# A change to a kernel

A Trainium2 kernel in raw Bass. Each change is traced through the code before it is run; then its result is given, and at the end why.

## The inputs

From the reference program:

~~~python
D_MODEL = 1024
BATCH = 1
SEQ = 512
DEPTH = 1
DEC_BATCH = 8
DEC_SEQ = 1
PAST_LEN = 4096
PAGE_SIZE = 128
HEAD_DIM = 64
W_MIX = D_MODEL
W_ATT = W_MIX // 2
W_MLSTM = W_MIX - W_ATT
H_ATT = W_ATT // HEAD_DIM
H_MLSTM = W_MLSTM // HEAD_DIM
DILATIONS = ((128, 1), (512, 4), (2048, 16))
MAX_WINDOW = 2048
ATT_BLOCK = 128
ROPE_THETA = 10000.0
CONV_W = 4
MLSTM_CHUNK = 64
PEER_HEADS = 8
PEER_NKEYS = 128
PEER_EXPERTS = PEER_NKEYS * PEER_NKEYS
PEER_DKEY = 256
PEER_TOPK = 16
PEER_BLOCK = 256
PROJ_SIZES = (W_ATT, W_ATT, W_ATT, 2 * W_MLSTM, W_MLSTM, 2 * H_MLSTM, W_MLSTM)
PROJ = sum(PROJ_SIZES)
EPS = 1e-6
NEG = -1e30
kernel_name = 'hymba_dilated_mlstm_peer_step'
_drawn_inputs = setup_inputs
def setup_inputs(seed: int = 0) -> dict:
    key = jax.random.key(seed)
    ks = jax.random.split(key, 24)
    f32 = jnp.float32
    def nrm(k, shape, scale):
        return scale * jax.random.normal(k, shape, f32)
    wb = min(MAX_WINDOW, PAST_LEN)
    forget_bias = jnp.linspace(3.0, 6.0, H_MLSTM, dtype=f32)
    b_gates = jnp.concatenate([nrm(ks[8], (DEPTH, H_MLSTM), 0.1),
                               forget_bias[None, :] + nrm(ks[9], (DEPTH, H_MLSTM), 0.1)], axis=-1)
    return {
        'x_prompt': nrm(ks[0], (BATCH, SEQ, D_MODEL), 1.0),
        'x_sample': nrm(ks[1], (DEC_BATCH, DEC_SEQ, D_MODEL), 1.0),
        'cache_attn_k': nrm(ks[2], (DEPTH, DEC_BATCH, wb, H_ATT, HEAD_DIM), 1.0),
        'cache_attn_v': nrm(ks[3], (DEPTH, DEC_BATCH, wb, H_ATT, HEAD_DIM), 1.0),
        'state_mlstm_C': nrm(ks[4], (DEPTH, DEC_BATCH, H_MLSTM, HEAD_DIM, HEAD_DIM), 0.1),
        'state_mlstm_n': nrm(ks[5], (DEPTH, DEC_BATCH, H_MLSTM, HEAD_DIM), 0.1),
        'state_mlstm_m': nrm(ks[6], (DEPTH, DEC_BATCH, H_MLSTM), 0.5),
        'state_mlstm_conv': nrm(ks[7], (DEPTH, DEC_BATCH, CONV_W - 1, 2 * W_MLSTM), 1.0),
        'norm1_g': 1.0 + nrm(ks[10], (DEPTH, D_MODEL), 0.02),
        'w_in': nrm(ks[11], (DEPTH, D_MODEL, PROJ), D_MODEL ** -0.5),
        'att_qnorm_g': 1.0 + nrm(ks[12], (DEPTH, HEAD_DIM), 0.02),
        'att_knorm_g': 1.0 + nrm(ks[13], (DEPTH, HEAD_DIM), 0.02),
        'b_gates': b_gates,
        'mlstm_conv_w': nrm(ks[14], (DEPTH, CONV_W, 2 * W_MLSTM), CONV_W ** -0.5),
        'mlstm_conv_b': nrm(ks[15], (DEPTH, 2 * W_MLSTM), 0.02),
        'mlstm_norm_g': 1.0 + nrm(ks[16], (DEPTH, W_MLSTM), 0.02),
        'w_out': nrm(ks[17], (DEPTH, W_MIX, D_MODEL), W_MIX ** -0.5),
        'norm2_g': 1.0 + nrm(ks[18], (DEPTH, D_MODEL), 0.02),
        'peer_w_query': nrm(ks[19], (DEPTH, D_MODEL, PEER_HEADS * PEER_DKEY), D_MODEL ** -0.5),
        'peer_qnorm_g': 1.0 + nrm(ks[20], (DEPTH, PEER_DKEY), 0.02),
        'peer_subkeys': nrm(ks[21], (DEPTH, PEER_HEADS, 2, PEER_NKEYS, PEER_DKEY // 2), (PEER_DKEY // 2) ** -0.5),
        'peer_u': nrm(ks[22], (DEPTH, PEER_EXPERTS, D_MODEL), D_MODEL ** -0.5),
        'peer_v': nrm(ks[23], (DEPTH, PEER_EXPERTS, D_MODEL), PEER_HEADS ** -0.5),
    }
def setup_inputs(seed=0):
    import zlib
    import numpy as np
    out = dict(_drawn_inputs(seed))
    spreads = {}
    factors = {'att_qnorm_g': 7.507,
     'att_knorm_g': 2.824,
     'mlstm_norm_g': 2.905,
     'norm2_g': 3.147,
     'peer_qnorm_g': 3.573}
    for name, (base, spread) in spreads.items():
        noise = np.random.default_rng([zlib.crc32(name.encode()), seed]).standard_normal(out[name].shape)
        drawn = base * np.exp(spread * noise) if base else spread * noise
        out[name] = jnp.asarray(drawn.astype(out[name].dtype))
    for name, factor in factors.items():
        out[name] = (out[name] * factor).astype(out[name].dtype)
    return out
~~~

## The kernel

This version passes the check below. Parts that the changes do not touch are left out, as marked.

~~~python
import math
import concourse.bass as bass
from concourse import mybir
F32 = mybir.dt.float32
BF16 = mybir.dt.bfloat16
U32 = mybir.dt.uint32
ALU = mybir.AluOpType
ACT = mybir.ActivationFunctionType
AX = mybir.AxisListType
P = 128
D = 1024
KT = D // P
SEQ = 512
DB = 8
NT = SEQ + DB
HALF = NT // 2
NPT = SEQ // P
NTT = NPT + 1
H = 8
DH = 64
WID = H * DH
CW = 4
TOPK = 16
NKEYS = 128
EPS = 1e-6
NEG = -1e30
LOWEST = -3.0e38
NCACHE = 2048
DIL = ((128, 1), (512, 4), (2048, 16))
GC = 4
NG = NKEYS // GC
TB = 32
NBLK = SEQ // TB
QUADS = TB // 4
NQUADS = SEQ // 4
NPAIRS = NQUADS // 2
PRING = 4
RING = 5
NSC = 16
ROWS = 4
AT_EXP = 21
AT_TABLES = 24
AT_GATES = 27
AT_V = 98
GATE_LAG = 2
AT_PREPARE = 112
AT_ROWS = 4
U_LOW_AT = {17: (0, 0), 18: (0, 2), 22: (1, 0), 23: (1, 2), 25: (2, 0), 26: (2, 2), 29: (3, 0), 30: (3, 2), 33: (4, 0), 34: (4, 2)}
C_IDENT, C_IOTA, C_MASK, C_CAUSAL, C_COS, C_SIN, C_SEL, C_SELH, C_COL, C_END = 0, 128, 256, 768, 896, 1056, 1216, 1224, 1232, 1296
P_G1, P_G2, P_GQN, P_CW, P_CB, P_GQ, P_GK, P_GM, P_BG8, P_M0, P_N0, P_END = (
    0, 8, 16, 18, 50, 58, 122, 186, 698, 700, 701, 768)
WGROUPS = ["mqk0", "mqk1", "q", "k", "v", "mv", "mo", "wo0", "wo1", "wq0", "wq1", "wq2", "wq3"]
def rows(i):
    return P if i < NPT else DB
def queries_before(h):
    if h == 0:
        return [(0, 0), (0, 1)]
    return ([(1, 0)] if h == 1 else []) + [(h, 1)] + ([(h + 1, 0)] if h + 1 < H else [])
# ... lines 59 to 88 left out
def trunk_and_peer(nc, I, O):
# ... lines 90 to 93 left out
    pa = nc.alloc_psum_tensor("psum", [P, 8, 512], F32)
# ... lines 95 to 97 left out
    def bank_of(key):
        return bank[place[key] % RING]
    def claim(eng, key):
        n = place[key]
        if n >= RING:
            eng.wait_ge(free[n % RING], n // RING)
        return bank[n % RING]
    def made(ins, key):
        ins.then_inc(full[place[key] % RING], 1)
    def arrived(eng, key):
        n = place[key]
        eng.wait_ge(full[n % RING], n // RING + 1)
        return bank[n % RING]
    def release(ins, key):
        ins.then_inc(free[place[key] % RING], 1)
    def emptied(eng, key):
        n = place[key]
        eng.wait_ge(free[n % RING], n // RING + 1)
    base = (nc.sbuf_base + 63) // 64 * 64
    def put(name, shape, dt, off):
        return nc.alloc_sbuf_tensor_at(name, shape, dt, offset=off)
    HT = KT * NT * 4
    a0 = base
    xT = put("xT", [P, KT, NT], F32, a0)
    hs0 = a0 + HT
    h_hi = put("h_hi", [P, KT, NT], BF16, hs0)
    h_lo = put("h_lo", [P, KT, NT], BF16, hs0 + HT // 2)
    ig, fx, lf, ax, lfm, cumB, nrow, mrow = [put(n, [H, NT], F32, hs0 + 2080 * k) for k, n in enumerate(
        ["ig", "fx", "lf", "ax", "lfm", "cumB", "nrow", "mrow"])]
    c0 = hs0 + HT
    tables = put("tables", [P, 4, SEQ], BF16, c0)
    s_int = put("s_int", [DB * H, 3, TOPK], U32, c0 + 4160)
    s_vrow = put("s_vrow", [DB * H, TOPK], U32, c0 + 4352)
    s_arow = put("s_arow", [DB * H, TOPK], U32, c0 + 4416)
    s_gate = put("s_gate", [DB * H, TOPK], F32, c0 + 4480)
    s_dots = put("s_dots", [DB * H, TOPK], F32, c0 + 4544)
    s_wts = put("s_wts", [DB * H, TOPK], F32, c0 + 4608)
    s_tmp = put("s_tmp", [DB * H, 2, TOPK], F32, c0 + 4672)
    s_who = put("s_who", [DB * H, 1], F32, c0 + 4800)
    s_junk = put("s_junk", [DB * H, DB], F32, c0 + 4864)
    ones_row = put("ones_row", [H, SEQ], F32, c0)
    arow = put("arow", [H, SEQ], F32, c0 + 2048)
    enm = put("enm", [H, SEQ], F32, c0 + 4096)
    sSc = put("sSc", [P, 3, DB, H], F32, c0 + 6144)
    PTs = put("PTs", [P, 192], F32, c0 + 6912)
    dP = put("dP", [64, H], F32, c0 + 7680)
    Pd = put("Pd", [DB, H], F32, c0 + 7712)
    k0 = c0 + 4 * NT * 4
    const = put("const", [P, C_END], F32, k0)
    par = put("par", [P, P_END], F32, k0 + C_END * 4)
# ... lines 148 to 153 left out
    ident = const[:, C_IDENT:C_IDENT + P]
    iota = const[:, C_IOTA:C_IOTA + P]
    column = const[:, C_COL:C_END].rearrange("p (b c) -> p b c", c=DB)
    maskt = const[:, C_MASK:C_MASK + SEQ]
# ... lines 158 to 172 left out
    SS = put("SS", [64, 385], F32, C0 + 14336)
# ... lines 174 to 176 left out
    qks = [put("qks0", [DB, WID], F32, C0 + 12288)]
    D0 = C0 + HT
    qkT = put("qkT", [P, KT, NT], F32, D0)
    mixT = put("mixT", [P, KT, NT], F32, D0)
    E0 = D0 + HT
    zq = put("zq", [P, NTT, WID], F32, E0)
    zk = put("zk", [P, NTT, WID], F32, E0 + 10240)
    atok = put("atok", [P, NPT, WID], F32, E0)
    dtok = zq[0:DB, NPT, :]
    ktok = put("ktok", [P, NPT, WID], F32, E0 + 10240)
    F0 = E0 + 20480
    zv = put("zv", [P, NTT, WID], F32, F0)
    Cst = put("Cst", [DH + 1, H, DH], F32, F0 + 4096)
# ... lines 190 to 200 left out
    OJ = [0, 512, 896, 1152]
# ... lines 202 to 217 left out
    assert X0 + 2048 <= nc.sbuf_usable_end, (X0 + 2048 - nc.sbuf_usable_end)
    vals = [put(f"vals{b}", [P, 2, TOPK], F32, E0 + 128 * b) for b in range(2)]
    ixs = [put(f"ixs{b}", [P, 2, TOPK], U32, E0 + 256 + 128 * b) for b in range(4)]
    CI = [put(f"CI{b}", [P, TOPK], U32, E0 + 768 + 64 * b) for b in range(2)]
    abu = put("abu", [P, 2, TOPK], U32, E0 + 896)
    abf = put("abf", [P, 2, TOPK], BF16, E0 + 1024)
    ranks16 = put("ranks16", [P, TOPK, TOPK], BF16, E0 + 1088)
    Ssb = [put(f"Ssb{b}", [P, 2, P], F32, G0 + 4096 + 1024 * b) for b in range(NSC)]
    rest = put("rest", [P, 2, P], F32, E0 + 4672)
    crest = put("crest", [P, TOPK * TOPK], F32, E0 + 5696)
    cand = put("cand", [P, TOPK, TOPK], F32, E0 + 6720)
    SC = put("SC", [P, NTT, P], F32, E0 + 7744)
    gt = put("gt", [P, NTT, P], F32, E0 + 10304)
    idx = put("idx", [P, NTT, 2, P], F32, E0 + 12864)
    M0 = F0 + 20480
    eq = [put(f"eq{b}", [P, 2, TOPK, TOPK], BF16, M0 + 1024 * b) for b in range(2)]
    ixf = put("ixf", [P, 2, TOPK], F32, M0 + 2048)
    picked = put("picked", [P, 2, TOPK, TOPK], F32, M0 + 2176)
    fold8 = put("fold8", [P, 2, 8, TOPK], F32, M0 + 4224)
    fold4 = put("fold4", [P, 2, 4, TOPK], F32, M0 + 5248)
    fold2 = put("fold2", [P, 2, 2, TOPK], F32, M0 + 5760)
    qz = put("qz", [P, 2, H, 64], F32, D0)
    qzsq = put("qzsq", [P, 2, H, 64], F32, D0 + 4096)
    u_raw = [put(f"u_raw{b}", [P, KT, GC * P], F32, W0 + 16384 * (1 - b)) for b in range(2)]
    u_hi = [put(f"u_hi{b}", [P, KT, GC * P], BF16, (F0, B0)[b]) for b in range(2)]
    u_lo = [put(f"u_lo{b}", [P, KT, GC * P], BF16, (D0 + 8192, B0 + 8192)[b]) for b in range(2)]
    act_f = [put(f"act_f{b}", [P, GC, NT], F32, C0 + 8320 * b) for b in range(2)]
    keys4 = put("keys4", [P, P, 4], BF16, D0)
    gateL = [put(f"gateL{b}", [P, 2, 2, P, 4], BF16, E0 + 4096 * b) for b in range(PRING)]
    oneL = [put(f"oneL{b}", [P, 2, P, 4], BF16, E0 + 16384 + 2048 * b) for b in range(2)]
    T0 = F0 + 8192
    stage = [put(f"stage{b}", [P, NKEYS, TB], F32, T0 + 16384 * b) for b in range(2)]
    oneR = [put(f"oneR{b}", [P, 2, P, 4], BF16, T0 + 32768 + 2048 * b) for b in range(PRING)]
    assert T0 + 32768 + 2048 * PRING <= W0
    v_raw = [put(f"v_raw{b}", [P, GC, D], F32, (T0, W0 + 16384)[b]) for b in range(2)]
    v_hi = [put(f"v_hi{b}", [P, GC, D], BF16, (T0 + 16384, W0)[b]) for b in range(2)]
    v_lo = [put(f"v_lo{b}", [P, GC, D], BF16, (T0 + 24576, W0 + 8192)[b]) for b in range(2)]
    a_in = [put(f"a_in{b}", [P, GC, SEQ], F32, (T0 + 32768, B0)[b]) for b in range(2)]
    g_in = [put(f"g_in{b}", [P, NBLK, GC, TB], F32, (E0, B0 + 8192)[b]) for b in range(2)]
    w_hi = [put(f"w_hi{b}", [P, GC, SEQ], BF16, (E0 + 8192, F0)[b]) for b in range(2)]
    w_lo = [put(f"w_lo{b}", [P, GC, SEQ], BF16, (E0 + 12288, F0 + 4096)[b]) for b in range(2)]
    w_f = [put(f"w_f{b}", [P, SEQ], F32, E0 + 16384 + 2048 * b) for b in range(2)]
    vrow = [put(f"vrow{b}", [DB * H, D], F32, C0 + 4096 * b) for b in range(ROWS)]
    upair = [pa[:, 2 * b:2 * b + 2, :] for b in range(2)]
    gbank = [pa[:, 4 + b, :] for b in range(4)]
    ybank = [pa[:, m, :] for m in range(KT)]
    def gate_parts(q):
        pair = pa[:, 4 + 2 * (q % 2):6 + 2 * (q % 2), :]
        return pair.rearrange("p j (t x e) -> p x e (j t)", t=2, x=2)
    d_qk = nc.dram_tensor("d_qk", (2, DB, WID), F32).ap()
    d_v = nc.dram_tensor("d_v", (DB, WID), F32).ap()
    d_g = nc.dram_tensor("d_g", (2, DB, H), F32).ap()
    d_new = nc.dram_tensor("d_new", (DB, H), F32).ap()
    d_h = nc.dram_tensor("d_h", (P, 32), F32).ap()
    d_gate = nc.dram_tensor("d_gate", (NBLK, P, NKEYS, TB), F32).ap()
    d_act = nc.dram_tensor("d_act", (NG, P, GC, SEQ), F32).ap()
    d_acts = nc.dram_tensor("d_acts", (NKEYS * P * DB, 1), F32).ap()
    v_rows = I["v"].rearrange("g p (c d) -> (g p c) d", d=D)
    def sems(names):
        return [sem(n) for n in names.split()]
    x_in = [sem(f"x_in{k}") for k in range(KT)]
    const_in, sel_in, wg_in, cst_in, sk_in = sems("const_in sel_in wg_in cst_in sk_in")
    w_in = [sem(f"w_in{b}") for b in range(2)]
    kv_in = [sem(f"kv_in{b}") for b in range(4)]
    dve, act_o, pool_o = sems("dve_order act_order pool_order")
    ones_set, sq_done, h_done, ax_done, ln_done, lf_done, m_done, enm_done = sems(
        "ones_set sq_done h_done ax_done ln_done lf_done m_done enm_done")
    conv_done, silu_done, kscaled, conv_out = sems("conv_done silu_done kscaled conv_out")
    rope_done, new_done, kp_out, vp_out, m_out = sems("rope_done new_done kp_out vp_out m_out")
    att_scored, att_exp, att_pv, att_out = sems("att_scored att_exp att_pv att_out")
    ml_diag, ml_exp, ml_wk, ml_normed, ml_norm = sems("ml_diag ml_exp ml_wk ml_normed ml_norm")
    scr_g, scr_qk, scr_v, scr_new, scr_h = sems("scr_g scr_qk scr_v scr_new scr_h")
    sml_in, ss_in, h4_in, c_in = sems("sml_in ss_in h4_in c_in")
    k_used, s_neg, s_exp, s_prob, v_weighted, v_used, d_summed = sems(
        "k_used s_neg s_exp s_prob v_weighted v_used decode_summed")
    ms_ready, ms_exp, ms_h, ms_C, ms_out, Cp_out = sems("ms_ready ms_exp ms_h ms_C ms_out Cp_out")
    sq2_done, h2_done, hhi_done, hs_done = sems("sq2_done h2_done hhi_done hs_done")
    g_sub, g_exp, tb_done, tb_high = sems("g_sub g_exp tb_done tb_high")
    qz_zero, s_used, rank_steps, one_hot, looked = sems("qz_zero scores_used rank_steps one_hot_ranks looked_up")
    keys_set, tb_made, tb_read, gl_one, gl_L, gl_R, gl_mm, gl_high, gl_ev = sems(
        "keys_set tb_made tb_read gl_one gl_L gl_R gl_mm gl_high gl_ev")
    g_stored, a_stored, as_stored = ([sem(f"{n}{b}") for b in range(2)] for n in ("g_stored", "a_stored", "as_stored"))
    u_in, v_in, gg_in, aa_in = ([sem(f"{n}{b}") for b in range(2)] for n in ("u_in", "v_in", "gg_in", "aa_in"))
    uhi_done, ulo_done, vhi_done, vlo_done = sems("uhi_done ulo_done vhi_done vlo_done")
    a_made, a_gelu, w_prod, whi_done, wlo_done, w_used, y_made, y_added = sems(
        "a_made a_gelu w_prod whi_done wlo_done w_used y_made y_added")
    s_steps, s_rows_set, dots_in, s_weighed, s_added, s_made, s_out = sems(
        "sample_steps sample_rows_set sample_dots_in sample_weighed sample_added sample_made sample_out")
    row_in = [sem(f"row_in{b}") for b in range(ROWS)]
    y_out = sem("y_out")
    CONV_OUT, KP_OUT, VP_OUT, MS_OUT, CP_OUT, SML_IN = 3 * 16, (NPT + 1) * 16, (NPT + 1) * 16, 3 * 16, 2 * 16, 9 * 16
    class Ordered:
        def __init__(self, eng, order):
            self.eng, self.order, self.count = eng, order, {}
        def __call__(self, ins, signal=None):
            s = signal or self.order
            self.count[s.name] = self.count.get(s.name, 0) + 1
            ins.then_inc(s, 1)
            self.eng.wait_ge(s, self.count[s.name])
        def release(self, ins, key):
            release(ins, key)
            emptied(self.eng, key)
    ATT = [(i, h) for i in range(NPT) for h in range(H)]
    UNITS = [(h, i, P) for h in range(H) for i in range(NPT)] + [(H, NPT, DB * H)]
    TILE = [(P, H * TOPK)] * NPT + [(DB * H, TOPK)]
    LASTS = {"mqk0": ("mqk", 3, 1), "mqk1": ("mqk", 7, 1), "wo0": ("wo", 3, 1), "wo1": ("wo", 7, 1)}
    LASTS.update({g: (g, NTT - 1) for g in ("q", "k", "v", "mo")}, mv=("mv", NPT - 1))
    LASTS.update({f"wq{g}": ("wq", 4 * g + 3, 1) for g in range(4)})
    def cache_slot(m):
        return m % 2 if m < DB else m % 4
    def cache_arrived(eng, m):
        loads = sum(cache_slot(n) == cache_slot(m) for n in range(m + 1))
        eng.wait_ge(kv_in[cache_slot(m)], 48 * loads)
        return kv[cache_slot(m)]
    def weights_arrived(eng, group):
        n = WGROUPS.index(group)
        eng.wait_ge(w_in[n % 2], 16 * (n // 2 + 1))
        return wr[n % 2]
    block = nc.Block()
    with nc.allow_non_contiguous_dma(reason="a few hundred small elements of the decode batch"), block as blk:
        @blk.sync
        def _(sp):
# ... lines 340 to 344 left out
            def load_weights(n):
                if n >= 2:
                    arrived(sp, LASTS[WGROUPS[n - 2]])
                sp.dma_start(wr[n % 2][:, :, :], I["w"][n]).then_inc(w_in[n % 2], 16)
            def load_cache(m):
                if 2 <= m < DB + 2:
                    sp.wait_ge(k_used, m - 1)
                elif m in (DB + 2, DB + 3):
                    arrived(sp, LASTS["mv"])
                elif m >= DB + 4:
                    sp.wait_ge(v_used, m - DB - 3)
                b, cache = m % DB, I["ck"] if m < DB else I["cv"]
                for g3, (_, dil) in enumerate(DIL):
                    sp.dma_start(kv[cache_slot(m)][:, g3, :],
                                 cache[b, NCACHE - P * dil:NCACHE:dil, :]).then_inc(kv_in[cache_slot(m)], 16)
# ... lines 360 to 382 left out
            def load_u(g):
                if g >= 2:
                    sp.wait_ge(ulo_done, 4 * (g - 1))
                sp.dma_start(u_raw[g % 2][:, :, :].rearrange("p k e -> p (k e)"), I["uT"][g]).then_inc(u_in[g % 2], 16)
            def store_activations(g):
                sp.wait_ge(a_gelu, GC * (g + 1))
                sp.dma_start(d_act[g], act_f[g % 2][:, :, 0:SEQ]).then_inc(a_stored[g % 2], 16)
                sp.dma_start(d_acts[GC * P * DB * g:GC * P * DB * (g + 1), :].rearrange("(c p b) o -> p c (b o)", p=P, b=DB),
                             act_f[g % 2][:, :, SEQ:NT]).then_inc(as_stored[g % 2], 16)
            def store_gates(n):
                sp.wait_ge(gl_ev, (n + 1) * QUADS)
                sp.dma_start(d_gate[n], stage[n % 2][:, :, :]).then_inc(g_stored[n % 2], 16)
            def load_v(g):
                if g >= 2:
                    sp.wait_ge(vlo_done, 4 * (g - 1))
                sp.dma_start(v_raw[g % 2][:, :, :].rearrange("p c d -> p (c d)"), I["v"][g]).then_inc(v_in[g % 2], 16)
            def load_activations(g):
                if g >= 2:
                    sp.wait_ge(w_prod, GC * (g - 1))
                sp.wait_ge(a_stored[g % 2], 16 * (g // 2 + 1))
                sp.dma_start(a_in[g % 2][:, :, :], d_act[g]).then_inc(aa_in[g % 2], 16)
            def load_gates(g):
                sp.dma_start(g_in[g % 2][:, :, :, :],
                             d_gate[:, :, GC * g:GC * (g + 1), :].rearrange("a p e t -> p a e t")).then_inc(gg_in[g % 2], 16)
# ... lines 407 to 440 left out
        def _(pool):
# ... lines 442 to 501 left out
            for u, (h, i, r) in enumerate(UNITS):
                P4 = lambda x: x.then_inc(pool_o, 1)
                pool.wait_ge(one_hot, u + 1)
                P4(pool.tensor_copy(ixf[0:r, :, :], ixs[u % 4][0:r, :, :]))
# ... lines 506 to 529 left out
        def _(act):
            A = act.activation
            def copy(key, dst, src):
                release(A(dst, src, ACT.Copy), key)
# ... lines 534 to 553 left out
            def mlstm_v(i):
                bk = arrived(act, ("mv", i))
                copy(("mv", i), mv1[0:rows(i), i, :, 0:DH], bk[0:rows(i), :].rearrange("p (h d) -> p h d", h=H))
            def output_gate(i):
                bk = arrived(act, ("mo", i))
                release(A(sgo[0:rows(i), i, :], bk[0:rows(i), :], ACT.Sigmoid), ("mo", i))
# ... lines 560 to 594 left out
            def decay(h):
# ... lines 596 to 605 left out
                for j in range(NPT):
                    ins = A(Dm[b][:, OJ[j]:OJ[j] + P], dm[:, j, :], ACT.Exp,
                            bias=st[:, 48 + j * H + h:49 + j * H + h])
                ins.then_inc(ml_exp, 1)
            emptied(act, ("aT",))
            act.wait_ge(att_out, NPT)
# ... lines 612 to 626 left out
            def queries(h, a):
                if h >= 2:
                    arrived(act, ("sc", h - 2, NPT - 1))
                m, gain = 2 * h + a, par[:, P_GQN + a:P_GQN + a + 1]
                for f in range(2):
                    bk = arrived(act, ("wq", m, f))
                    A(qg[h % 2][:, a, f * HALF:(f + 1) * HALF], bk[:, 0:HALF], ACT.Identity, scale=gain)
                    if f == 1:
                        A(qz[:, a, h, h:64:H], bk[:, HALF - DB:HALF], ACT.Identity, scale=gain)
                        A(qzsq[:, a, h, h:64:H], bk[:, HALF - DB:HALF], ACT.Square)
                    release(A(qsq[h % 2][:, a, f * HALF:(f + 1) * HALF], bk[:, 0:HALF], ACT.Square), ("wq", m, f))
            def scores_out(u):
                h, i, r = UNITS[u]
                bk = arrived(act, ("sc", h, i))
                if u >= NSC:
                    act.wait_ge(s_used, u - NSC + 1)
                col = i * H + h % H
                A(nv[0:r, col:col + 1], bk[0:r, 256:257], ACT.Copy)
                release(A(Ssb[u % NSC][0:r, :, :], bk[0:r, 0:256].rearrange("p (a n) -> p a n", a=2), ACT.Copy),
                        ("sc", h, i))
            def u_high(g):
                act.wait_ge(u_in[g % 2], (g // 2 + 1) * 16)
                if g >= 2:
                    act.wait_ge(a_made, (g - 1) * GC)
                for s in range(4):
                    A(u_hi[g % 2][:, 2 * s:2 * s + 2, :], u_raw[g % 2][:, 2 * s:2 * s + 2, :], ACT.Copy
                      ).then_inc(uhi_done, 1)
            def gelu(n):
                g, c = n // GC, n % GC
                act.wait_ge(a_made, n + 1)
                if c == 0 and g >= 2:
                    act.wait_ge(a_stored[g % 2], 16 * (g // 2))
                    act.wait_ge(as_stored[g % 2], 16 * (g // 2))
                A(act_f[g % 2][:, c, :].rearrange("p (f t) -> p f t", f=2), upair[n % 2][:, :, 0:HALF], ACT.Gelu
                  ).then_inc(a_gelu, 1)
            def evacuate(q):
                n = q // QUADS
                if q % QUADS == 0 and n >= 2:
                    act.wait_ge(g_stored[n % 2], 16 * (n // 2))
                act.wait_ge(gl_mm, q + 1)
                at = 4 * (q % QUADS)
                A(stage[n % 2][:, :, at:at + 4], gate_parts(q)[:, 0, :, :], ACT.Copy).then_inc(gl_high, 1)
            def v_high(g):
                act.wait_ge(v_in[g % 2], (g // 2 + 1) * 16)
                if g >= 2:
                    act.wait_ge(w_used, g - 1)
                for s in range(GC):
                    A(v_hi[g % 2][:, s, :], v_raw[g % 2][:, s, :], ACT.Copy).then_inc(vhi_done, 1)
            def w_high(n):
                g, c = n // GC, n % GC
                act.wait_ge(w_prod, n + 1)
                if g == 1 and c == 0:
                    act.wait_ge(a_made, NKEYS - GC)
                A(w_hi[g % 2][:, c, :], w_f[n % 2][:, :], ACT.Copy).then_inc(whi_done, 1)
# ... lines 681 to 717 left out
        def _(v):
            do = Ordered(v, dve)
            tt, ts, stt = v.tensor_tensor, v.tensor_scalar, v.scalar_tensor_tensor
            def inv_sqrt(y, x, t):
                do(ts(t.bitcast(U32), x.bitcast(U32), 1, None, ALU.logical_shift_right))
                do(ts(y.bitcast(U32), t.bitcast(U32), -1.0, float(0x5F3759DF), ALU.mult, ALU.add))
                for _ in range(3):
                    do(tt(t, y, y, ALU.mult))
                    do(stt(t, t, -0.5, x, ALU.mult, ALU.mult))
                    do(stt(y, t, 1.5, y, ALU.add, ALU.mult))
            def head_stat(src, tmp, i):
                r = rows(i)
                do(tt(tmp[0:r, :], src, src, ALU.mult))
                do(v.tensor_reduce(nv[0:r, i * H:(i + 1) * H], tmp[0:r, :].rearrange("p (h d) -> p h d", h=H),
                                   AX.X, ALU.add))
            def inv_rms(n):
                do(ts(nv, nv, 1.0 / n, EPS, ALU.mult, ALU.add))
                inv_sqrt(ny, nv, na)
# ... lines 736 to 865 left out
            def row_max(n):
                i, h = ATT[n]
                w = (i + 1) * P
                bk = arrived(v, ("S", i, h))
                if n >= 3:
                    v.wait_ge(att_exp, n - 2)
                release(v.tensor_tensor_reduce(Sb[n % 3][:, 0:w], bk[:, 0:w], maskt[:, 384 - i * P:SEQ], 1.0, -3e38,
                                               ALU.add, ALU.max, st[:, 312 + n % 3:313 + n % 3]), ("S", i, h))
            def minus_row_max(n):
                emptied(v, ("S", *ATT[n]))
                ts(st[:, 315 + n % 3:316 + n % 3], st[:, 312 + n % 3:313 + n % 3], -1.0, None, ALU.mult
                   ).then_inc(att_scored, 1)
            def divide(i):
                v.wait_ge(att_pv, H * (i + 1))
                l0 = 20 + 8 * (i % 2)
                do(v.reciprocal(st[:, 36:44], st[:, l0:l0 + 8]))
                do(tt(atok[:, i, :].rearrange("p (h d) -> p h d", h=H),
                      acc[i % 2][:, :].rearrange("p (h d) -> p h d", h=H),
                      st[:, 36:44].unsqueeze(2).to_broadcast([P, H, DH]), ALU.mult), att_out)
            def weigh_values(b):
                values = cache_arrived(v, DB + b)[:, :, :].rearrange("p g (h d) -> p g h d", h=H)
                probs = PTs[:, :].rearrange("p (g b h) -> p g b h", g=3, b=DB)[:, :, b, :]
                tt(values, values, probs.unsqueeze(3).to_broadcast([P, 3, H, DH]), ALU.mult).then_inc(v_weighted, 1)
            for n in range(2):
                row_max(n)
# ... lines 891 to 919 left out
            def diagonal(h):
                bk = arrived(v, ("nM", h))
                if h >= 1:
                    v.wait_ge(ml_exp, h)
                do(tt(dm[:, :, :], bk[:, :].rearrange("p (j t) -> p j t", j=NPT),
                      causal.unsqueeze(1).to_broadcast([P, NPT, P]), ALU.add), ml_diag)
# ... lines 926 to 990 left out
            for k in range(KT):
                v.wait_ge(hhi_done, k + 1)
                tt(h_lo[:, k, :], hT[:, k, :], h_hi[:, k, :], ALU.subtract).then_inc(hs_done, 1)
            v.wait_ge(Cp_out, CP_OUT)
            at = {}
            def step(name, ins):
                at[name] = len(at) + 1
                ins.then_inc(rank_steps, 1)
            def after(name):
                v.wait_ge(rank_steps, at[name])
            do(v.tensor_copy(ranks16[:, :, :], iota[:, 0:TOPK].unsqueeze(2).to_broadcast([P, TOPK, TOPK])))
            def picks_of(tensor, u):
                h, i, r = UNITS[u]
                return tensor[0:r, i, (h % H) * TOPK:(h % H + 1) * TOPK]
            def first8(u, a):
                r = UNITS[u][2]
                step(("first", u, a), v.max(vals[u % 2][0:r, a, 0:8], Ssb[u % NSC][0:r, a, :]))
            def index8(u, a):
                r = UNITS[u][2]
                after(("first", u, a))
                step(("index", u, a), v.max_index(ixs[u % 4][0:r, a, 0:8], vals[u % 2][0:r, a, 0:8],
                                                  Ssb[u % NSC][0:r, a, :]))
            def strike8(u, a):
                r = UNITS[u][2]
                ins = v.match_replace(rest[0:r, a, :], vals[u % 2][0:r, a, 0:8], Ssb[u % NSC][0:r, a, :], LOWEST)
                if a == 0:
                    step(("rest", u, a), ins)
                else:
                    ins.then_inc(s_used, 1)
            def second8(u, a):
                r = UNITS[u][2]
                if a == 0:
                    after(("rest", u, a))
                else:
                    v.wait_ge(s_used, u + 1)
                step(("second", u, a), v.max(vals[u % 2][0:r, a, 8:16], rest[0:r, a, :]))
            def index16(u, a):
                r = UNITS[u][2]
                after(("second", u, a))
                step(("index2", u, a), v.max_index(ixs[u % 4][0:r, a, 8:16], vals[u % 2][0:r, a, 8:16],
                                                   rest[0:r, a, :]))
            def sums(u):
                r = UNITS[u][2]
                after(("second", u, 1))
                step(("sums", u), tt(cand[0:r, :, :], vals[u % 2][0:r, 0, :].unsqueeze(2).to_broadcast([r, TOPK, TOPK]),
                                     vals[u % 2][0:r, 1, :].unsqueeze(1).to_broadcast([r, TOPK, TOPK]), ALU.add))
            def flat(u):
                return cand[0:UNITS[u][2], :, :].rearrange("p a b -> p (a b)")
            def sum_first8(u):
                after(("sums", u))
                step(("sum first", u), v.max(picks_of(SC, u)[:, 0:8], flat(u)))
            def sum_strike8(u):
                after(("sum first", u))
                step(("sum rest", u), v.match_replace(crest[0:UNITS[u][2], :], picks_of(SC, u)[:, 0:8], flat(u), LOWEST))
            def sum_index8(u):
                step(("sum index", u), v.max_index(CI[u % 2][0:UNITS[u][2], 0:8], picks_of(SC, u)[:, 0:8], flat(u)))
            def sum_second8(u):
                after(("sum rest", u))
                step(("sum second", u), v.max(picks_of(SC, u)[:, 8:16], crest[0:UNITS[u][2], :]))
            def sum_index16(u):
                after(("sum second", u))
                step(("sum index2", u), v.max_index(CI[u % 2][0:UNITS[u][2], 8:16], picks_of(SC, u)[:, 8:16],
                                                    crest[0:UNITS[u][2], :]))
            def rank_halves(u):
                r = UNITS[u][2]
                after(("sum index2", u))
                step(("rank1", u), ts(abu[0:r, 0, :], CI[u % 2][0:r, :], 4, None, ALU.logical_shift_right))
                step(("rank2", u), ts(abu[0:r, 1, :], CI[u % 2][0:r, :], 15, None, ALU.bitwise_and))
            def rank_copy(u):
                r = UNITS[u][2]
                after(("rank2", u))
                step(("ranks", u), v.tensor_copy(abf[0:r, :, :], abu[0:r, :, :]))
            def rank_rows(u):
                r = UNITS[u][2]
                after(("ranks", u))
                if u >= 2:
                    v.wait_ge(looked, u - 1)
                tt(eq[u % 2][0:r, :, :, :], abf[0:r, :, :].unsqueeze(2).to_broadcast([r, 2, TOPK, TOPK]),
                   ranks16[0:r, :, :].unsqueeze(1).to_broadcast([r, 2, TOPK, TOPK]), ALU.is_equal).then_inc(one_hot, 1)
            def u_low(g, s):
                v.wait_ge(uhi_done, g * 4 + s + 1)
                tt(u_lo[g % 2][:, 2 * s:2 * s + 2, :], u_raw[g % 2][:, 2 * s:2 * s + 2, :],
                   u_hi[g % 2][:, 2 * s:2 * s + 2, :], ALU.subtract).then_inc(ulo_done, 1)
            for u in range(len(UNITS) + 2):
                a, c, d = u < len(UNITS), 0 <= u - 1 < len(UNITS), 0 <= u - 2
# ... lines 1076 to 1116 left out
            def by_head(tensor, i):
                r, n = TILE[i]
                return tensor[0:r, i, 0:n].rearrange("p (h k) -> p h k", k=TOPK)
            def per_head(stat, i):
                r, n = TILE[i]
                return stat[0:r, i * H:i * H + n // TOPK].unsqueeze(2).to_broadcast([r, n // TOPK, TOPK])
            for i in range(NTT):
                sc3 = by_head(SC, i)
                step(("lessmax", i), tt(by_head(gt, i), sc3, sc3[:, :, 0:1].to_broadcast([TILE[i][0], TILE[i][1] // TOPK, TOPK]),
                                        ALU.subtract))
            for i in range(NTT):
                after(("lessmax", i))
# ... lines 1129 to 1139 left out
            for i in range(NTT):
                after(("share", i))
                ins = tt(by_head(gt, i), by_head(gt, i), per_head(nv, i), ALU.mult)
                if i < NPT:
                    ins.then_inc(tb_done, 1)
                else:
                    step("decode gates", ins)
            for s in range(4):
                u_low(6, s)
            for i in range(NPT):
                t = slice(i * P, (i + 1) * P)
                bk = gbank[i]
                v.wait_ge(tb_made, i + 1)
                v.tensor_copy(tables[:, 2, t], bk[:, 2 * P:3 * P]).then_inc(tb_high, 1)
                v.tensor_copy(tables[:, 0, t], bk[:, 0:P])
                v.tensor_copy(tables[:, 1, t], bk[:, P:2 * P])
                v.wait_ge(tb_high, i + 1)
                tt(tables[:, 3, t], bk[:, 2 * P:3 * P], tables[:, 2, t], ALU.subtract).then_inc(tb_read, 1)
            n64 = DB * H
            after("decode gates")
            sdo = Ordered(v, s_steps)
            first, second = idx[0:n64, NPT, 0, 0:TOPK], idx[0:n64, NPT, 1, 0:TOPK]
            sdo(v.tensor_copy(s_gate[:, :], gt[0:n64, NPT, 0:TOPK]))
            sdo(v.tensor_tensor_reduce(s_junk[:, :], seld, iota[0:n64, 0:DB], 1.0, 0.0, ALU.mult, ALU.add, s_who[:, :]))
            sdo(ts(s_tmp[:, 0, :], second, float(DB), s_who[:, :], ALU.mult, ALU.add))
            sdo(stt(s_arow[:, :], first, float(DB * P), s_tmp[:, 0, :], ALU.mult, ALU.add))
            sdo(v.tensor_copy(s_int[:, 0, :], first))
            sdo(ts(s_int[:, 1, :], s_int[:, 0, :], 2, None, ALU.logical_shift_right))
            sdo(ts(s_int[:, 2, :], s_int[:, 0, :], 3, None, ALU.bitwise_and))
            sdo(v.tensor_copy(s_tmp[:, 0, :], s_int[:, 1, :]))
            sdo(v.tensor_copy(s_tmp[:, 1, :], s_int[:, 2, :]))
            sdo(stt(s_tmp[:, 0, :], s_tmp[:, 0, :], float(P * GC), s_tmp[:, 1, :], ALU.mult, ALU.add))
            sdo(stt(s_vrow[:, :], second, float(GC), s_tmp[:, 0, :], ALU.mult, ALU.add), s_rows_set)
            v.wait_ge(tb_read, NPT)
            v.wait_ge(hs_done, KT)
            do(v.tensor_copy(keys4[:, :, :], iota.unsqueeze(2).to_broadcast([P, P, 4])), keys_set)
            keys = keys4[:, :, :].unsqueeze(1).to_broadcast([P, 2, P, 4])
            def gate_rows(u):
                each = lambda row: tables[:, row, 8 * u:8 * u + 8].rearrange(
                    "p (q t) -> p q t", q=2).unsqueeze(2).to_broadcast([P, 2, P, 4])
                tt(oneL[u % 2][:, :, :, :], keys, each(0), ALU.is_equal).then_inc(gl_one, 1)
                if u >= PRING:
                    v.wait_ge(gl_mm, 2 * (u - PRING + 1))
                tt(oneR[u % PRING][:, :, :, :], keys, each(1), ALU.is_equal).then_inc(gl_R, 1)
                v.wait_ge(gl_one, u + 1)
                for part in range(2):
                    tt(gateL[u % PRING][:, part, :, :, :], oneL[u % 2][:, :, :, :], each(2 + part), ALU.mult
                       ).then_inc(gl_L, 1)
            def add_gate_parts(q):
                n = q // QUADS
                v.wait_ge(gl_high, q + 1)
                at = 4 * (q % QUADS)
                part = stage[n % 2][:, :, at:at + 4]
                tt(part, part, gate_parts(q)[:, 1, :, :], ALU.add).then_inc(gl_ev, 1)
            def v_low(g, s):
                v.wait_ge(vhi_done, g * GC + s + 1)
                if g >= 2 and s == 0:
                    v.wait_ge(w_used, g - 1)
                tt(v_lo[g % 2][:, s, :], v_raw[g % 2][:, s, :], v_hi[g % 2][:, s, :], ALU.subtract).then_inc(vlo_done, 1)
            def weigh(n):
                g, c = n // GC, n % GC
                if c == 0:
                    v.wait_ge(gg_in[g % 2], (g // 2 + 1) * 16)
                    v.wait_ge(aa_in[g % 2], (g // 2 + 1) * 16)
                    if g >= 2:
                        v.wait_ge(w_used, g - 1)
                tt(w_f[n % 2][:, :].rearrange("p (a t) -> p a t", a=NBLK),
                   a_in[g % 2][:, c, :].rearrange("p (a t) -> p a t", a=NBLK), g_in[g % 2][:, :, c, :],
                   ALU.mult).then_inc(w_prod, 1)
            def w_low(n):
                g, c = n // GC, n % GC
                v.wait_ge(whi_done, n + 1)
                tt(w_lo[g % 2][:, c, :], w_f[n % 2][:, :], w_hi[g % 2][:, c, :], ALU.subtract).then_inc(wlo_done, 1)
            def prepare(g):
                n = g * GC
# ... lines 1215 to 1229 left out
            for n in range(6 * GC, NKEYS):
# ... lines 1231 to 1237 left out
                if n == AT_PREPARE:
                    v.wait_ge(gl_mm, NQUADS)
                    prepare(0)
            v.wait_ge(a_made, NKEYS - GC)
            def sample_row(s):
                v.wait_ge(row_in[s % ROWS], 16 * (s // ROWS + 1))
                if s == 0:
                    v.wait_ge(dots_in, 16 * TOPK)
                    sdo(tt(s_wts[:, :], s_dots[:, :], s_gate[:, :], ALU.mult), s_weighed)
                    ins = ts(s_acc[:, :], vrow[s][:, :], s_wts[:, s:s + 1], None, ALU.mult)
                else:
                    v.wait_ge(s_added, s)
                    ins = stt(s_acc[:, :], vrow[s % ROWS][:, :], s_wts[:, s:s + 1], s_acc[:, :], ALU.mult, ALU.add)
                ins.then_inc(s_added, 1)
            for g in range(1, NG):
                prepare(g)
# ... lines 1254 to 1263 left out
        def _(pe):
            def product(dst, pairs, key=None, each=None):
                for n, (l, r) in enumerate(pairs):
                    if each:
                        pe.wait_ge(each, n + 1)
                    mm = pe.matmul(dst, l, r, start=(n == 0), stop=(n == len(pairs) - 1))
                if key:
                    made(mm, key)
                return mm
            def turn(dst, src, n):
                return pe.transpose(dst, src, ident[0:n, 0:n])
# ... lines 1275 to 1292 left out
            def token_tile(g, i):
                w, r = weights_arrived(pe, g), rows(i)
                bk = claim(pe, (g, i))
                product(bk[0:r, :], [(hT[:, k, i * P:i * P + r], w[:, k, :]) for k in range(KT)], (g, i))
# ... lines 1297 to 1324 left out
            def decode_values(b, g):
                if g == 0:
                    pe.wait_ge(v_weighted, b + 1)
                mm = pe.matmul(dacc[0:DB, :], column[:, b, :], kv[cache_slot(DB + b)][:, g, :],
                               start=(b == 0 and g == 0), stop=(b == DB - 1 and g == 2), skip_group_check=True)
                if g == 2:
                    mm.then_inc(v_used, 1)
# ... lines 1332 to 1344 left out
            def scores(i, h):
                bk = claim(pe, ("S", i, h))
                ps = slice(64 * (h % 2), 64 * (h % 2) + 64)
                product(bk[:, 0:(i + 1) * P], [(qT[ps, h // 2, i * P:(i + 1) * P], kT[ps, h // 2, 0:(i + 1) * P])],
                        ("S", i, h))
            def values(n):
                i, h = ATT[n]
                emptied(pe, ("PT", i, h))
                if h == 0 and i >= 2:
                    pe.wait_ge(att_out, i - 1)
                product(acc[i % 2][:, h * DH:(h + 1) * DH],
                        [(PTb[n % 3][:, j, :], zv[:, j, h * DH:(h + 1) * DH]) for j in range(i + 1)]
                        ).then_inc(att_pv, 1)
# ... lines 1358 to 1383 left out
            def minus_max(h):
                bk = claim(pe, ("nM", h))
                product(bk[:, :], [(sel[:, h, :], nrow[:, 0:SEQ])], ("nM", h))
# ... lines 1387 to 1439 left out
            def query(h, a):
                m = 2 * h + a
                w = weights_arrived(pe, f"wq{m // 4}")
                for f in range(2):
                    bk = claim(pe, ("wq", m, f))
                    product(bk[:, 0:HALF], [(w[:, k, (m % 4) * P:(m % 4 + 1) * P], hT[:, k, halves[f]])
                                            for k in range(KT)], ("wq", m, f), h2_done)
# ... lines 1447 to 1463 left out
            def up(n):
                g, c = n // GC, n % GC
                if c == 0:
                    pe.wait_ge(ulo_done, g * 4 + 4)
                if n >= 2:
                    pe.wait_ge(a_gelu, n - 1)
                for k in range(KT):
                    for x, (w, hs) in enumerate(((u_hi, h_hi), (u_hi, h_lo), (u_lo, h_hi))):
                        for f in range(2):
                            mm = pe.matmul(upair[n % 2][:, f, 0:HALF], w[g % 2][:, k, c * P:(c + 1) * P],
                                           hs[:, k, halves[f]], start=(k == 0 and x == 0), stop=(k == KT - 1 and x == 2))
                mm.then_inc(a_made, 1)
            def transposed_tables():
                pe.wait_ge(looked, len(UNITS))
                for i in range(NPT):
                    pe.wait_ge(tb_done, i + 1)
                    for x, src in enumerate((idx[:, i, 0, :], idx[:, i, 1, :], gt[:, i, :])):
                        mm = turn(gbank[i][:, x * P:(x + 1) * P], src, P)
                    mm.then_inc(tb_made, 1)
            def gates(q):
                u = q // 2
                if q % 2 == 0:
                    pe.wait_ge(gl_R, u + 1)
                    pe.wait_ge(gl_L, 2 * (u + 1))
                if q >= 2:
                    pe.wait_ge(gl_ev, q - 1)
                for t in range(4):
                    at = (t % 2) * 2 * P
                    mm = pe.matmul(gbank[2 * (q % 2) + t // 2][:, at:at + 2 * P], oneR[u % PRING][:, q % 2, :, t],
                                   gateL[u % PRING][:, :, q % 2, :, t], start=True, stop=True)
                mm.then_inc(gl_mm, 1)
            for i in range(NPT - 3, NPT):
                emptied(pe, ("sc", H - 1, i))
            emptied(pe, ("sc", H, NPT))
            for n in range(NKEYS):
                up(n)
                if n == AT_TABLES:
                    transposed_tables()
                if 0 <= n - AT_GATES < NPAIRS:
                    gates(2 * (n - AT_GATES))
                    gates(2 * (n - AT_GATES) + 1)
            pe.wait_ge(gl_ev, NQUADS)
            for g in range(NG):
                pe.wait_ge(vlo_done, g * GC + GC)
# ... lines 1508 to 1526 left out
def constants():
# ... lines 1528 to 1539 left out
    ang = (pos[:, None] * inv[None, :]).astype(np.float32)
    for at, fn in ((C_COS, np.cos), (C_SIN, np.sin)):
        t = fn(ang.astype(np.float64)).astype(np.float32).reshape(NTT, P, 32)
        c[:, at:at + 160] = t.transpose(1, 0, 2).reshape(P, 160)
    c[0:64, C_SEL:C_SELH] = (np.arange(64)[:, None] // H == np.arange(DB)[None, :])
    c[:, C_COL:C_END] = np.eye(DB).reshape(1, DB * DB)
# ... lines 1546 to 1550 left out
def kernel(x_prompt, x_sample, cache_attn_k, cache_attn_v, state_mlstm_C, state_mlstm_n, state_mlstm_m,
# ... lines 1552 to 1557 left out
    A = np.ascontiguousarray
    def by_part(w):
        w = np.asarray(w)
        return w.reshape(-1, P, w.shape[-1]).transpose(1, 0, 2)
    x_all = np.concatenate([np.asarray(x_prompt).reshape(SEQ, D), np.asarray(x_sample).reshape(DB, D)])
    w = np.asarray(w_in)[0]
    at = dict(q=0, k=WID, v=2 * WID, mqk0=3 * WID, mqk1=4 * WID, mv=5 * WID, mo=6 * WID + 16)
    wo, wq = np.asarray(w_out)[0], np.asarray(peer_w_query)[0]
    groups = []
    for g in WGROUPS:
        if g in at:
            groups.append(w[:, at[g]:at[g] + 512])
        else:
            src = wo if g[:2] == "wo" else wq
# ... lines 1572 to 1585 left out
    par[:, P_N0:P_N0 + DH] = np.repeat(np.asarray(state_mlstm_n)[0].reshape(-1, DH), 2, axis=0)
    ins = dict(
        const=const, par=par, sel=sel,
        xT=A(by_part(x_all.T)),
# ... lines 1590 to 1604 left out
    nc = bacc.Bacc("TRN2", target_bir_lowering=False, num_devices=1)
    arrays = {f"in_{n}": a for n, a in ins.items()}
    I = {n: nc.dram_tensor(f"in_{n}", a.shape, mb.dt.from_np(a.dtype), kind="ExternalInput").ap() for n, a in ins.items()}
    O = {n: nc.dram_tensor(f"out_{n}", s, F32, kind="ExternalOutput").ap() for n, s in outs.items()}
# ... lines 1609 to 1622 left out
~~~

## The check

Each version is built for the chip and then run in the instruction-level simulator with its race detector on. The run must end, and the outputs must be finite and agree with the reference within bounds. A version can fail by a data race, a semaphore race, a deadlock, NaN or inf, wrong values, a read of memory that it has not written, or a refusal by the build. The simulator fills memory that was never written with NaN and refuses most reads of bytes that still belong to an earlier tile.

## Change 1, to the kernel above

~~~diff
--- before.py
+++ after.py
@@ -125,7 +125,6 @@
     ig, fx, lf, ax, lfm, cumB, nrow, mrow = [put(n, [H, NT], F32, hs0 + 2080 * k) for k, n in enumerate(
         ["ig", "fx", "lf", "ax", "lfm", "cumB", "nrow", "mrow"])]
     c0 = hs0 + HT
-    tables = put("tables", [P, 4, SEQ], BF16, c0)
     s_int = put("s_int", [DB * H, 3, TOPK], U32, c0 + 4160)
     s_vrow = put("s_vrow", [DB * H, TOPK], U32, c0 + 4352)
     s_arow = put("s_arow", [DB * H, TOPK], U32, c0 + 4416)
@@ -242,12 +241,13 @@
     u_hi = [put(f"u_hi{b}", [P, KT, GC * P], BF16, (F0, B0)[b]) for b in range(2)]
     u_lo = [put(f"u_lo{b}", [P, KT, GC * P], BF16, (D0 + 8192, B0 + 8192)[b]) for b in range(2)]
     act_f = [put(f"act_f{b}", [P, GC, NT], F32, C0 + 8320 * b) for b in range(2)]
-    keys4 = put("keys4", [P, P, 4], BF16, D0)
-    gateL = [put(f"gateL{b}", [P, 2, 2, P, 4], BF16, E0 + 4096 * b) for b in range(PRING)]
-    oneL = [put(f"oneL{b}", [P, 2, P, 4], BF16, E0 + 16384 + 2048 * b) for b in range(2)]
+    tables = put("tables", [P, 4, SEQ], F32, D0)
+    g_high = put("g_high", [P, SEQ], BF16, E0 + 16384)
+    keyrow = put("keyrow", [P, P], BF16, E0 + 17408)
+    gateL = [put(f"gateL{b}", [P, 8, 2, P], BF16, E0 + 4096 * b) for b in range(PRING)]
     T0 = F0 + 8192
     stage = [put(f"stage{b}", [P, NKEYS, TB], F32, T0 + 16384 * b) for b in range(2)]
-    oneR = [put(f"oneR{b}", [P, 2, P, 4], BF16, T0 + 32768 + 2048 * b) for b in range(PRING)]
+    oneR = [put(f"oneR{b}", [P, 8, P], BF16, T0 + 32768 + 2048 * b) for b in range(PRING)]
     assert T0 + 32768 + 2048 * PRING <= W0
     v_raw = [put(f"v_raw{b}", [P, GC, D], F32, (T0, W0 + 16384)[b]) for b in range(2)]
     v_hi = [put(f"v_hi{b}", [P, GC, D], BF16, (T0 + 16384, W0)[b]) for b in range(2)]
@@ -294,8 +294,8 @@
     sq2_done, h2_done, hhi_done, hs_done = sems("sq2_done h2_done hhi_done hs_done")
     g_sub, g_exp, tb_done, tb_high = sems("g_sub g_exp tb_done tb_high")
     qz_zero, s_used, rank_steps, one_hot, looked = sems("qz_zero scores_used rank_steps one_hot_ranks looked_up")
-    keys_set, tb_made, tb_read, gl_one, gl_L, gl_R, gl_mm, gl_high, gl_ev = sems(
-        "keys_set tb_made tb_read gl_one gl_L gl_R gl_mm gl_high gl_ev")
+    keys_set, tb_made, tb_read, gl_L, gl_mm, gl_high, gl_ev = sems(
+        "keys_set tb_made tb_read gl_L gl_mm gl_high gl_ev")
     g_stored, a_stored, as_stored = ([sem(f"{n}{b}") for b in range(2)] for n in ("g_stored", "a_stored", "as_stored"))
     u_in, v_in, gg_in, aa_in = ([sem(f"{n}{b}") for b in range(2)] for n in ("u_in", "v_in", "gg_in", "aa_in"))
     uhi_done, ulo_done, vhi_done, vlo_done = sems("uhi_done ulo_done vhi_done vlo_done")
@@ -1150,11 +1150,10 @@
                 t = slice(i * P, (i + 1) * P)
                 bk = gbank[i]
                 v.wait_ge(tb_made, i + 1)
-                v.tensor_copy(tables[:, 2, t], bk[:, 2 * P:3 * P]).then_inc(tb_high, 1)
-                v.tensor_copy(tables[:, 0, t], bk[:, 0:P])
-                v.tensor_copy(tables[:, 1, t], bk[:, P:2 * P])
+                v.tensor_copy(g_high[:, t], bk[:, 2 * P:3 * P]).then_inc(tb_high, 1)
+                v.tensor_copy(tables[:, 0:3, t], bk[:, 0:3 * P].rearrange("p (x t) -> p x t", x=3))
                 v.wait_ge(tb_high, i + 1)
-                tt(tables[:, 3, t], bk[:, 2 * P:3 * P], tables[:, 2, t], ALU.subtract).then_inc(tb_read, 1)
+                tt(tables[:, 3, t], bk[:, 2 * P:3 * P], g_high[:, t], ALU.subtract).then_inc(tb_read, 1)
             n64 = DB * H
             after("decode gates")
             sdo = Ordered(v, s_steps)
@@ -1172,19 +1171,16 @@
             sdo(stt(s_vrow[:, :], second, float(GC), s_tmp[:, 0, :], ALU.mult, ALU.add), s_rows_set)
             v.wait_ge(tb_read, NPT)
             v.wait_ge(hs_done, KT)
-            do(v.tensor_copy(keys4[:, :, :], iota.unsqueeze(2).to_broadcast([P, P, 4])), keys_set)
-            keys = keys4[:, :, :].unsqueeze(1).to_broadcast([P, 2, P, 4])
+            do(v.tensor_copy(keyrow[:, :], iota), keys_set)
             def gate_rows(u):
-                each = lambda row: tables[:, row, 8 * u:8 * u + 8].rearrange(
-                    "p (q t) -> p q t", q=2).unsqueeze(2).to_broadcast([P, 2, P, 4])
-                tt(oneL[u % 2][:, :, :, :], keys, each(0), ALU.is_equal).then_inc(gl_one, 1)
+                row = lambda x, t: tables[:, x, 8 * u + t:8 * u + t + 1]
                 if u >= PRING:
                     v.wait_ge(gl_mm, 2 * (u - PRING + 1))
-                tt(oneR[u % PRING][:, :, :, :], keys, each(1), ALU.is_equal).then_inc(gl_R, 1)
-                v.wait_ge(gl_one, u + 1)
-                for part in range(2):
-                    tt(gateL[u % PRING][:, part, :, :, :], oneL[u % 2][:, :, :, :], each(2 + part), ALU.mult
-                       ).then_inc(gl_L, 1)
+                for t in range(8):
+                    ts(oneR[u % PRING][:, t, :], keyrow[:, :], row(1, t), None, ALU.is_equal)
+                    ts(gateL[u % PRING][:, t, 0, :], keyrow[:, :], row(0, t), row(2, t), ALU.is_equal, ALU.mult)
+                    ins = ts(gateL[u % PRING][:, t, 1, :], keyrow[:, :], row(0, t), row(3, t), ALU.is_equal, ALU.mult)
+                ins.then_inc(gl_L, 1)
             def add_gate_parts(q):
                 n = q // QUADS
                 v.wait_ge(gl_high, q + 1)
@@ -1483,14 +1479,13 @@
             def gates(q):
                 u = q // 2
                 if q % 2 == 0:
-                    pe.wait_ge(gl_R, u + 1)
-                    pe.wait_ge(gl_L, 2 * (u + 1))
+                    pe.wait_ge(gl_L, u + 1)
                 if q >= 2:
                     pe.wait_ge(gl_ev, q - 1)
                 for t in range(4):
                     at = (t % 2) * 2 * P
-                    mm = pe.matmul(gbank[2 * (q % 2) + t // 2][:, at:at + 2 * P], oneR[u % PRING][:, q % 2, :, t],
-                                   gateL[u % PRING][:, :, q % 2, :, t], start=True, stop=True)
+                    mm = pe.matmul(gbank[2 * (q % 2) + t // 2][:, at:at + 2 * P], oneR[u % PRING][:, 4 * (q % 2) + t, :],
+                                   gateL[u % PRING][:, 4 * (q % 2) + t, :, :], start=True, stop=True)
                 mm.then_inc(gl_mm, 1)
             for i in range(NPT - 3, NPT):
                 emptied(pe, ("sc", H - 1, i))
~~~

### Trace

**Step 1. The diff, hunk by hunk.**
- Hunk 1 removes `tables` (BF16, 4096 bytes) from `c0`.
- Hunk 2 drops `keys4` and `oneL`. It adds `tables` in F32 at `D0`, `g_high` at `E0 + 16384` and `keyrow` at `E0 + 17408`. It reshapes `gateL` to `[P, 8, 2, P]` at `E0 + 4096 * b` and `oneR` to `[P, 8, P]`.
- Hunk 3 drops semaphores `gl_one` and `gl_R`.
- Hunk 4 changes the table read-out: `g_high` takes the bf16 gate, one copy takes rows 0 to 2 in F32, and the subtract uses `g_high`.
- Hunk 5 writes `keyrow` and builds 24 `ts` results per `gate_rows(u)`, with one `gl_L` increment.
- Hunk 6 changes the PE wait to `gl_L >= u + 1` and the operand slices to `4 * (q % 2) + t`.

**Step 2. `tables` at D0.** The size is 4 × 512 × 4 = 8192 bytes, so it covers D0 to D0+8192. `u_lo[0]` starts at `D0 + 8192`, so they touch without overlap. `qz` (2 × 8 × 64 × 4 = 4096) and `qzsq` (4096 at `D0 + 4096`) lie underneath. Does PE still read them when `tables` is written? PE has passed `emptied(pe, ("sc", H, NPT))` before `up(0)`, and DVE writes only after `v.wait_ge(tb_made, i + 1)`, which comes from PE at n = 24. Those decode scores were evacuated before that, so the old readers are finished.

**Step 3. `gateL` and `oneR` sizes.** `gateL` is 8 × 2 × 128 × 2 = 4096 bytes, four of them end at E0+16384. `oneR` is 8 × 128 × 2 = 2048 bytes, the same as before. The ring has the same pitch. `g_high` takes E0+16384 to E0+17408 and `keyrow` (256 bytes) E0+17408 to E0+17664. The new names do not overlap each other.

**Step 4. What else lies at E0+16384?** Quoted: `SC` at `E0 + 7744`, `gt` at `E0 + 10304`, `idx = put("idx", [P, NTT, 2, P], F32, E0 + 12864)`. NTT = 5. `idx` is 5 × 2 × 128 × 4 = 5120 bytes, so it ends at E0+17984. Tile i starts at E0 + 12864 + 1024·i:
- tile 3: E0+15936 to E0+16960, with a = 1 from E0+16448;
- tile 4 (decode): E0+16960 to E0+17984, with a = 1 from E0+17472.

So `g_high` overlaps tile 3 from E0+16384 and tile 4, a = 0, up to E0+17408. The previous occupant, `oneL`, was first written in `gate_rows`, after `v.wait_ge(tb_read, NPT)` and after the decode chain. `g_high` is written inside the read-out loop itself. The question is whether all readers of these `idx` bytes are done by then.

**Step 5. First trip, i = 0.** DVE runs `v.wait_ge(tb_made, 1)` and then `v.tensor_copy(g_high[:, 0:128], ...)`, which writes E0+16384 to E0+16640. That is `idx[:, 3, 0, 112:128]` and `idx[:, 3, 1, 0:48]`. PE, in `transposed_tables`, runs i = 0, 1, 2, 3 and reads `idx[:, i, 0, :]` and `idx[:, i, 1, :]`. Its waits are `looked` and `tb_done >= i + 1`. DVE raised all four `tb_done` increments before entering the loop, so nothing in DVE's loop holds PE. DVE at i = 0 knows only that PE finished tile 0. PE's reads of tile 3 come after that increment in PE's stream, and no wait on either side orders them against DVE's write.

Could another line order them? `tb_made >= 4` is awaited only at i = 3. Neither `gl_ev` nor `tb_high` connects PE to this write. The Trainium skill's big-picture page says that engines run in parallel and synchronize only through semaphores, and that unsynced concurrent access to one memory is a hazard. This pair is unordered.

**Step 6. Middle trips.** At i = 1 the write covers E0+16640 to E0+16896, again in tile 3, a = 1, after `tb_made >= 2` only. At i = 2 it covers E0+16896 to E0+17152, the end of tile 3 and the start of tile 4, after `tb_made >= 3`. All three precede knowledge of tile 3's transposes. At i = 3 the bytes are E0+17152 to E0+17408, in tile 4 only.

**Step 7. The decode reader.** `first = idx[0:n64, NPT, 0, 0:TOPK]` lies at E0+16960 to E0+17024. The i = 2 write covers all of it. DVE reads `first` after the loop in `sdo(stt(s_arow[:, :], first, ...))` and `sdo(v.tensor_copy(s_int[:, 0, :], first))`. It would therefore read pairs of bf16 gates as F32 on any schedule, giving wrong expert rows for the eight decode tokens. `second` at E0+17472 to E0+17536 lies under `keyrow`, but `keyrow` is written after the chain, so it stays intact.

**Step 8. Read-out copies.** `tables[:, 0:3, t]` from `bk[:, 0:3 * P]` matches as [P, 3, 128]. It reads one PSUM bank on VectorE and writes SBUF in F32, which is legal. The subtract waits `tb_high >= i + 1`, after `g_high`'s increment. `tb_read` rises on the subtract, queued behind the copy, and `NPT` is awaited before `gate_rows`.

**Step 9. `gate_rows` and ring waits.** `ts` takes [P, 1] F32 scalars from `tables`; both share a dtype, as the skill's VectorE page asks. Keys 0 to 127 are exact in bf16. The high gate, rounded from F32 to bf16 on output, gives the same value as `g_high`, and row 3 holds the remainder. At u = 0 one `gl_L` increment occurs and PE awaits 1; at u = 4 DVE first awaits `gl_mm >= 2`; at u = 63 PE awaits 64. The removed `gl_one` guarded only `oneL`. The final `ts` carries the signal for 23 earlier ones on VectorE's strict FIFO queue.

**Step 10. `gates`.** For q = 0, t = 0 to 3 uses slots 0 to 3; for q = 1, slots 4 to 7. Both match `8 * u + t`. The moving operand is [P, 2, 128], so 256 columns at `at` 0 or 256 fit one bank. No deadlock appears.

**Step 11. Later occupants.** `w_f[0]` at `E0 + 16384` overlies `g_high` and `keyrow`, but `prepare(0)` follows `gl_mm >= NQUADS`. The body of `prepare` is left out; nothing rests on it.

**Step 12. Weighing.** Two faults share one cause, `g_high` lying on `idx`. The unordered PE read of tile 3 against DVE's write at i = 0 exists by construction and is met first. The overwritten decode indices are certain too, but would show later. The forecast is that the race detector stops the run at the `g_high` write against the `idx` transposes.

Verdict before the run: it fails with a data race (chance of passing: 2 in 100).

### Result

The version failed with a data race.

~~~text
RaceCondition: Single-core race (core 0)
WRITE(g_high_193) without proper synchronization with prior op READ(idx_174) which is PE instruction #2633, but this WRITE is only synchronized with PE instructions through #2626.
Prior Instruction I-12556 :  PE Matmult wait:S[tb_done]>=4 out=[dt.float32@psum_set+3584:[[4096, 128], [1, 128]]] in=[dt.float32@const_76_set:[[1296, 128], [1, 128]], dt.float32@idx_174_set+768:[[1280, 128], [1, 128]]] start_tensor_calc=True stop_tensor_calc=True is_transpose=True tile_size=(128, 128) tile_position=(0, 0) 
Current Instruction I-6011 : DVE TensorCopy wait:S[tb_made]>=1 out=[dt.bfloat16@g_high_193_set:[[512, 128], [1, 128]]] in=[dt.float32@psum_set+2304:[[4096, 128], [1, 128]]]  update:S[tb_high]++1
~~~

## Trying a fix

Step 5 found this. The message's `g_high_193` write waits only for `S[tb_made]>=1`, PE through #2626; PE #2633, waiting for `S[tb_done]>=4`, reads `idx_174_set+768`, tile 3, a = 0. Moving `g_high` and `keyrow` into the space freed at `c0` cures this and step 7.

~~~diff
--- before.py
+++ after.py
@@ -243,6 +243,6 @@
     act_f = [put(f"act_f{b}", [P, GC, NT], F32, C0 + 8320 * b) for b in range(2)]
     tables = put("tables", [P, 4, SEQ], F32, D0)
-    g_high = put("g_high", [P, SEQ], BF16, E0 + 16384)
-    keyrow = put("keyrow", [P, P], BF16, E0 + 17408)
+    g_high = put("g_high", [P, SEQ], BF16, c0)
+    keyrow = put("keyrow", [P, P], BF16, c0 + 1024)
     gateL = [put(f"gateL{b}", [P, 8, 2, P], BF16, E0 + 4096 * b) for b in range(PRING)]
     T0 = F0 + 8192
~~~

The two tensors end at `c0 + 1280`, below `s_int` at `c0 + 4160`, inside the 4096 bytes where the old `tables` was written at the same point of the loop, so `idx` stays whole for PE and the decode chain. No wait or count changes. The remaining risk is the 8192-byte `tables` at `D0`, first written after the failed instruction: a left-out tensor could still use those bytes. That seems unlikely. Chance of passing: 89 in 100.

The patched version passed the check.

The run confirms that the new places at `c0` cure the race in the simulator; the patched version was not run on a chip. The patch adds no wait and keeps the whole change. The forecast left open whether a left-out tensor still uses the bytes of `tables` at `D0`; the run reported no conflict there. No run tested the move of `keyrow` alone, and step 7 found its old place harmless to `second`.

## Why change 1 failed

The harm is real on a chip: the Trainium skill's architecture page says that engines synchronize only through semaphores and calls unsynced access to the same memory a hazard. Before the change, `oneL` was first written at these bytes after `tb_read` had reached `NPT`; its last increment follows the wait for `tb_made` >= 4, and so all of PE's transposes. Overwriting `first` is wrong apart from timing (not run).

The trace in hindsight. Steps 4 and 5 decided it and hold: the byte range of `idx`, then the missing wait. Step 7 names a second fault, `first` overwritten at i = 2. The failing run stopped before it, and the patched version does not have it, since `g_high` no longer touches `idx`. The patched version keeps `gate_rows` and the single `gl_L` increment, so its pass supports steps 9 and 10 in the simulator only. Step 11 met the left-out `prepare` and rested nothing on it.

To carry over. When a scratch buffer moves to an address whose earlier occupant was first written later, compute the byte range of everything still live there, and check that the new, earlier write is ordered after the last read of each tile it covers, not only after that of the tile of its own trip.
